# A change to a kernel

A Trainium2 kernel in Tile for eight cores. Each change is traced through the code before it is run; then its result is given, and at the end why.

## The inputs

From the reference program:

~~~python
D_MODEL = 1024
BATCH = 1
SEQ = 512
DEPTH = 2
CTX_LEN = 256
GRID_W = 64
EPS = 1e-6
A_HEADS = 4
A_QK_DIM = 64
A_V_DIM = 2 * A_QK_DIM
A_WIDTH = A_HEADS * A_V_DIM
ROPE_FREQS = A_QK_DIM // 4
ROPE_BASE = 10000.0
Q_BLOCK = 128
B_WIDTH = D_MODEL - A_WIDTH
B_GROUPS = 4
B_GROUP_CH = B_WIDTH // B_GROUPS
B_CHUNK = 128
EV_IN = 3 * A_WIDTH + 2 * B_WIDTH
EV_SPLITS = [A_WIDTH, 2 * A_WIDTH, 3 * A_WIDTH, 3 * A_WIDTH + B_WIDTH]
CONV_WIDTH = 31
N_KEYS = 128
N_EXPERTS = N_KEYS * N_KEYS
PEER_HEADS = 8
PEER_KEY_DIM = 128
PEER_TOPK = 16
PEER_TOKEN_BLOCK = 128
N_EVEN = (DEPTH + 1) // 2
N_ODD = DEPTH // 2
kernel_name = "hybrid_diffattn_gmlp_conformer_peer_dit"
_drawn_inputs = setup_float32
def setup_float32(seed: int = 0) -> dict:
    key = jax.random.key(0)
    ks = iter(jax.random.split(key, 32))
    def nrm(shape, scale):
        return jax.random.normal(next(ks), shape, jnp.float32) * scale
    D = D_MODEL
    return {
        'x': nrm((BATCH, SEQ, D), 1.0),
        'c': nrm((BATCH, D), 1.0),
        'ctx': nrm((BATCH, CTX_LEN, D), 1.0),
        'c_ctx': nrm((D,), 1.0),
        'ada_w': nrm((DEPTH, D, 6 * D), D ** -0.5),
        'ada_b': nrm((DEPTH, 6 * D), 0.02),
        'ev_w_in': nrm((N_EVEN, D, EV_IN), D ** -0.5),
        'ev_w_out': nrm((N_EVEN, A_WIDTH + B_WIDTH, D), (A_WIDTH + B_WIDTH) ** -0.5),
        'ev_q_gain': 1.0 + nrm((N_EVEN, A_QK_DIM), 0.05),
        'ev_k_gain': 1.0 + nrm((N_EVEN, A_QK_DIM), 0.05),
        'ev_lam': nrm((N_EVEN, 4, A_QK_DIM), 0.1),
        'ev_subln_g': 1.0 + nrm((N_EVEN, A_V_DIM), 0.05),
        'ev_vnorm_g': 1.0 + nrm((N_EVEN, B_WIDTH), 0.05),
        'ev_vnorm_b': nrm((N_EVEN, B_WIDTH), 0.02),
        'ev_sgu_w': nrm((N_EVEN, B_GROUPS, B_CHUNK, B_CHUNK), B_CHUNK ** -0.5),
        'ev_sgu_b': 1.0 + nrm((N_EVEN, B_GROUPS, B_CHUNK), 0.05),
        'od_pw1_w': nrm((N_ODD, D, 2 * D), D ** -0.5),
        'od_pw1_b': nrm((N_ODD, 2 * D), 0.02),
        'od_dw_w': nrm((N_ODD, CONV_WIDTH, D), CONV_WIDTH ** -0.5),
        'od_dw_b': nrm((N_ODD, D), 0.02),
        'od_ln_g': 1.0 + nrm((N_ODD, D), 0.05),
        'od_ln_b': nrm((N_ODD, D), 0.02),
        'od_pw2_w': nrm((N_ODD, D, D), D ** -0.5),
        'od_pw2_b': nrm((N_ODD, D), 0.02),
        'peer_wq': nrm((DEPTH, D, PEER_HEADS * 2 * PEER_KEY_DIM), D ** -0.5),
        'peer_keys': nrm((DEPTH, PEER_HEADS, 2, N_KEYS, PEER_KEY_DIM), PEER_KEY_DIM ** -0.5),
        'peer_down': nrm((DEPTH, N_EXPERTS, D), D ** -0.5),
        'peer_up': nrm((DEPTH, N_EXPERTS, D), PEER_HEADS ** -0.5),
    }
def setup_float32(seed=0):
    import zlib
    import numpy as np
    out = dict(_drawn_inputs(seed))
    spreads = {}
    factors = {'ev_q_gain': 4.748,
     'ev_k_gain': 4.454,
     'ev_vnorm_b': 3.445,
     'od_pw1_b': 6.762,
     'od_dw_b': 4.88,
     'od_ln_g': 3.077,
     'od_ln_b': 6.589,
     'od_pw2_b': 4.6}
    for name, (base, spread) in spreads.items():
        noise = np.random.default_rng([zlib.crc32(name.encode()), seed]).standard_normal(out[name].shape)
        drawn = base * np.exp(spread * noise) if base else spread * noise
        out[name] = __import__('jax').numpy.asarray(drawn.astype(out[name].dtype))
    for name, factor in factors.items():
        out[name] = (out[name] * factor).astype(out[name].dtype)
    return out
def setup_inputs():
    return {k: jnp.asarray(v).astype(jnp.bfloat16) for k, v in setup_float32(0).items()}
~~~

## The kernel

This version passes the check below. Parts that the changes do not touch are left out, as marked.

~~~python
import math
import numpy as np
import concourse.bass as bass
import concourse.tile as tile
from concourse import mybir
from concourse.masks import make_identity
from concourse.kernels.custom_comms.mesh import (
    tile_mesh_allgather_device,
    tile_mesh_alltoall_device,
)
RG = [list(range(8))]
F32 = mybir.dt.float32
BF = mybir.dt.bfloat16
I32 = mybir.dt.int32
AF = mybir.ActivationFunctionType
OP = mybir.AluOpType
AX = mybir.AxisListType
CORES = ("core_a", "core_b", "hbm")
EPS = 1e-6
ds = bass.ds
def input_shard_spec():
    return {
        "c": (None, CORES),
        "c_ctx": (CORES,),
        "ada_w": (None, CORES, None),
        "ev_sgu_w": (None, None, "hbm", None),
        "ev_sgu_b": (None, None, "hbm"),
# ... lines 28 to 33 stand in the diff
    n = np.arange(512)
    inv = 10000.0 ** (-np.arange(16, dtype=np.float32) / 16)
    ang = np.stack([(n // 64)[:, None] * inv, (n % 64)[:, None] * inv], 1)
    cos, sin = np.cos(ang), np.sin(ang)
    C = np.ones((768, 2, 2, 16), np.float32)
    S = np.zeros((768, 2, 2, 16), np.float32)
    C[:512, :, 0], C[:512, :, 1] = cos, cos
    S[:512, :, 0], S[:512, :, 1] = -sin, sin
    t = np.stack([C.reshape(768, 64), S.reshape(768, 64)], 1)
    return np.ascontiguousarray(t.reshape(6, 128, 128).transpose(1, 0, 2)).astype(np.float32)
# ... lines 44 to 47 left out
    for a0, na, nb in RECTS:
        for a in range(a0, a0 + na):
            for b in range(nb):
                out.append(a * 16 + b)
    return np.array(out, np.int64)
# ... lines 53 to 59 stand in the diff
        tmp = sb.tile([128, 8, 64], F32, name="tmp")
        rst = sb.tile([128, 64], F32, name="rst")
        def mm1(dt=F32):
            return ps.tile([128, 512 if dt == F32 else 1024], dt, name="mm", tag="mm", bufs=4)
        def big(shape, name):
            return sb.tile(shape, BF, name=name, tag="S16", bufs=4)
        pid = nc.sync.partition_id()
        vpid = nc.vector.partition_id()
        mxg = tc.sbuf_pool(name="mxp", bufs=1)
        mx_ = mxg.__enter__()
        cc = mx_.tile([128, 2], BF, name="cc")
        dma(out=cc[:, 0:1], in_=ins["c"][0].rearrange("(p o) -> p o", o=1))
        dma(out=cc[:, 1:2], in_=ins["c_ctx"].rearrange("(p o) -> p o", o=1))
        ada = sb.tile([128, 2, 6144], BF, name="ada", tag="W", bufs=1)
        dma(out=ada[:, 0, 0:2048], in_=ins["ada_w"][0, :, 0:2048])
        bias_n = mx_.tile([96, 128], BF, name="bias_n")
        dma(out=bias_n[:], in_=ins["ada_b"].rearrange("l (k f) -> (l k) f", f=128))
        xr = big([128, 6, 1024], "xr")
        xv = ins["x"][0].rearrange("(t p) d -> p t d", p=128)
        cv = ins["ctx"][0].rearrange("(t p) d -> p t d", p=128)
        for t in range(4):
            dma(out=xr[:, t], in_=xv[:, t])
# ... lines 82 to 122 stand in the diff
        V.memset(ones[:], 1.0)
        eps = sb.tile([128, 1], F32, name="eps")
        V.memset(eps[:], EPS)
        iota_i = sb.tile([128, 128, 16], BF, name="iota_i")
        G.iota(iota_i[:], pattern=[[1, 128], [0, 16]], base=0, channel_multiplier=0, allow_small_or_imprecise_dtypes=True)
        iota_a = sb.tile([128, 16, 16], BF, name="iota_a")
        G.iota(iota_a[:], pattern=[[1, 16], [0, 16]], base=0, channel_multiplier=0, allow_small_or_imprecise_dtypes=True)
        iota_k = sb.tile([128, 128], I32, name="iota_k")
        G.iota(iota_k[:], pattern=[[1, 128]], base=0, channel_multiplier=0)
        codes = sb.tile([128, NC_], I32, name="codes")
        off = 0
        for a0, na, nb in RECTS:
            G.iota(codes[:, off:off + na * nb], pattern=[[16, na], [1, nb]], base=a0 * 16, channel_multiplier=0)
            off += na * nb
        th = mx_.tile([128, 2], F32, name="th")
        S.activation(th[:], cc[:], AF.Tanh, scale=0.5)
        V.scalar_tensor_tensor(out=th[:], in0=th[:], scalar=1.0, in1=cc[:], op0=OP.add, op1=OP.mult)
        sc_ = mx_.tile([128, 2], BF, name="sc_")
        V.tensor_scalar(out=sc_[:], in0=th[:], scalar1=0.5, scalar2=None, op0=OP.mult)
        pb = mm1(BF)
        T.transpose(pb[:, 0:96], bias_n[:], ident[0:96, 0:96])
        biasT = sb.tile([128, 96], F32, name="biasT")
        V.tensor_copy(out=biasT[:], in_=pb[:, 0:96])
        pa = mm1()
# ... lines 147 to 153 stand in the diff
        V.tensor_reduce(out=m0[:].rearrange("p a b -> p (a b)"), in_=mar[:].rearrange("p r f -> p f r"), axis=AX.X, op=OP.add)
        V.tensor_tensor(out=m0[:], in0=m0[:], in1=biasT[:, 0:16].unsqueeze(2).to_broadcast([128, 16, 2]), op=OP.add)
        V.tensor_scalar(out=m0[:, 8:16], in0=m0[:, 8:16], scalar1=1.0, scalar2=None, op0=OP.add)
        ssq = mx_.tile([128, 6], F32, name="ssq")
        junk = mx_.tile([128, 1024], BF, name="junk", tag="pr", bufs=2)
        for t in range(6):
            S.activation(junk[:], xr[:, t], AF.Square, accum_out=ssq[:, t:t + 1])
        rs = mx_.tile([128, 6], F32, name="rs")
        S.activation(rs[:], ssq[:], AF.Sqrt, scale=1.0 / 1024, bias=eps[:])
        V.reciprocal(out=rs[:], in_=rs[:])
        for t in range(6):
            V.tensor_scalar(out=xr[:, t], in0=xr[:, t], scalar1=rs[:, t:t + 1], scalar2=None, op0=OP.mult)
        hT = big([128, 8, 768], "hT")
        for c in range(8):
            pt = mm1(BF)
            for t in range(6):
                T.transpose(pt[:, t * 128:(t + 1) * 128], xr[:, t, c * 128:(c + 1) * 128], ident[:])
            if c % 2:
                S.activation(hT[:, c, 0:512], pt[:, 0:512], AF.Identity, scale=m0[:, 8 + c, 0:1], bias=m0[:, c, 0:1])
                S.activation(hT[:, c, 512:768], pt[:, 512:768], AF.Identity, scale=m0[:, 8 + c, 1:2], bias=m0[:, c, 1:2])
            else:
                V.tensor_scalar(out=hT[:, c, 0:512], in0=pt[:, 0:512], scalar1=m0[:, 8 + c, 0:1], scalar2=m0[:, c, 0:1], op0=OP.mult, op1=OP.add)
                V.tensor_scalar(out=hT[:, c, 512:768], in0=pt[:, 512:768], scalar1=m0[:, 8 + c, 1:2], scalar2=m0[:, c, 1:2], op0=OP.mult, op1=OP.add)
        hch = mx_.tile([128, 8, 128], BF, name="hch")
        V.tensor_copy(out=hch[:], in_=hT[:, :, ds((vpid // 2) * 128, 128)])
        hown = mx_.tile([128, 8, 64], BF, name="hown")
        V.tensor_copy(out=hown[:], in_=hT[:, :, ds(vpid * 64, 64)])
# ... lines 181 to 184 left out
        V.tensor_copy(out=xT[:].rearrange("p c n -> p (c n)"), in_=px[:, 0:512])
# ... lines 186 to 190 left out
        V.tensor_copy(out=mb[:], in_=pm[:, 0:80])
# ... lines 192 to 194 left out
        V.tensor_reduce(out=m1[:], in_=mbr[:].rearrange("p r f -> p f r"), axis=AX.X, op=OP.add)
        V.tensor_tensor(out=m1[:], in0=m1[:], in1=biasT[:, 16:96], op=OP.add)
# ... lines 197 to 203 left out
        vecs = sb.tile([128, 63], F32, name="vecs")
        V.tensor_copy(out=vecs[:], in_=pv[:, 0:63])
        psg = mm1(BF)
        for g in range(4):
            T.transpose(psg[:, g * 64:(g + 1) * 64], sguw[:, g], ident[0:64, 0:64])
        sguT = mx_.tile([128, 4, 64], BF, name="sguT")
        V.tensor_copy(out=sguT[:].rearrange("p g n -> p (g n)"), in_=psg[:, 0:256])
        prs = mm1()
        T.matmul(prs[0:1, 0:256], lhsT=ones[:, 0:1], rhs=sguT[:].rearrange("p g n -> p (g n)"), start=True, stop=True)
        rsum = mx_.tile([1, 4, 64], BF, name="rsum")
        V.tensor_copy(out=rsum[:].rearrange("p g n -> p (g n)"), in_=prs[0:1, 0:256])
        lp = mx_.tile([128, 2, 64], F32, name="lp")
        V.tensor_tensor(out=lp[:], in0=lamt[:].rearrange("p (a b) e -> p a b e", b=2)[:, :, 0], in1=lamt[:].rearrange("p (a b) e -> p a b e", b=2)[:, :, 1], op=OP.mult)
        l2 = mx_.tile([128, 2], F32, name="l2")
        V.tensor_reduce(out=l2[:], in_=lp[:], axis=AX.X, op=OP.add)
        S.activation(l2[:], l2[:], AF.Exp)
        neglam = mx_.tile([128, 1], F32, name="neglam")
        lam_init = 0.8 - 0.6 * math.exp(-0.0)
        V.tensor_tensor(out=neglam[:], in0=l2[:, 1:2], in1=l2[:, 0:1], op=OP.subtract)
        V.tensor_scalar(out=neglam[:], in0=neglam[:], scalar1=-lam_init, scalar2=None, op0=OP.add)
        Cg = mx_.tile([128, 6, 2, 64], F32, name="Cg")
        Sg = mx_.tile([128, 6, 2, 64], F32, name="Sg")
        for j in range(2):
            V.tensor_tensor(out=Cg[:, :, j], in0=rope[:, :, 0], in1=gains[:, j].unsqueeze(1).to_broadcast([128, 6, 64]), op=OP.mult)
            for h in range(2):
# ... lines 229 to 243 stand in the diff
        for t in range(6):
            pq = mm1()
            for c in range(8):
                T.matmul(pq[:, 0:256], lhsT=hT[:, c, t * 128:(t + 1) * 128], rhs=wqkv[:, c], start=(c == 0), stop=(c == 7))
            S.copy(out=qkv[:, t].rearrange("p a b -> p (a b)"), in_=pq[:, 0:128])
            V.tensor_copy(out=vt[:, t], in_=pq[:, 128:256])
        sq = rope
# ... lines 251 to 253 left out
        V.tensor_tensor(out=sq[:], in0=qkv[:], in1=qkv[:], op=OP.mult)
        V.tensor_reduce(out=r12[:], in_=sq[:].rearrange("p t j e -> p (t j) e"), axis=AX.X, op=OP.add)
        S.activation(r12[:], r12[:], AF.Sqrt, scale=1.0 / 64, bias=eps[:])
        V.reciprocal(out=r12[:], in_=r12[:])
        V.tensor_tensor(out=qkv[:].rearrange("p t j e -> p (t j) e"), in0=qkv[:].rearrange("p t j e -> p (t j) e"),
                        in1=r12[:].unsqueeze(2).to_broadcast([128, 12, 64]), op=OP.mult)
# ... lines 260 to 262 left out
        for h in range(2):
            V.tensor_tensor(out=swv[:, :, h], in0=qv[:, :, 1 - h], in1=sgv[:, :, h], op=OP.mult)
        V.tensor_tensor(out=sq[:], in0=qkv[:], in1=Cg[:], op=OP.mult)
        V.tensor_tensor(out=qh[:], in0=sq[:], in1=sw[:], op=OP.add)
        qT = mx_.tile([64, 512], BF, name="qT")
        kT = mx_.tile([64, 768], BF, name="kT")
        ptq = mm1(BF)
        for t in range(4):
            T.transpose(ptq[0:64, t * 128:(t + 1) * 128], qh[:, t, 0], ident[:])
        S.copy(out=qT[:], in_=ptq[0:64, 0:512])
        ptk = mm1(BF)
# ... lines 274 to 280 stand in the diff
            pss = acc2()
            sv = pss[:].rearrange("p a b -> p (a b)")
            T.matmul(sv[:, 0:512], lhsT=qT[:, t * 128:(t + 1) * 128], rhs=kT[:, 0:512], start=True, stop=True)
            T.matmul(sv[:, 512:768], lhsT=qT[:, t * 128:(t + 1) * 128], rhs=kT[:, 512:768], start=True, stop=True)
            V.tensor_reduce(out=mx[:, t:t + 1], in_=sv[:, 0:768], axis=AX.X, op=OP.max)
            V.tensor_scalar(out=mx[:, t:t + 1], in0=mx[:, t:t + 1], scalar1=-0.125, scalar2=None, op0=OP.mult)
            pr = mx_.tile([128, 768], BF, name="pr", tag="pr", bufs=2)
            S.activation(pr[:], sv[:, 0:768], AF.Exp, scale=0.125, bias=mx[:, t:t + 1], accum_out=sm[:, t:t + 1])
            V.reciprocal(out=sm[:, t:t + 1], in_=sm[:, t:t + 1])
            V.tensor_scalar(out=pr[:], in0=pr[:], scalar1=sm[:, t:t + 1], scalar2=None, op0=OP.mult)
            ppt = mm1(BF)
            for k in range(6):
                T.transpose(ppt[:, k * 128:(k + 1) * 128], pr[:, k * 128:(k + 1) * 128], ident[:])
            V.tensor_copy(out=PT[:, :, t * 128:(t + 1) * 128], in_=ppt[:, 0:768].rearrange("p (k n) -> p k n", k=6))
        po = mm1()
        for k in range(6):
            T.matmul(po[:], lhsT=vt[:, k], rhs=PT[:, k], start=(k == 0), stop=(k == 5))
        oT = mx_.tile([128, 8, 64], BF, name="oT")
        S.copy(out=oT[:].rearrange("p s n -> p (s n)"), in_=po[:])
        oR = mx_.tile([128, 8, 64], BF, name="oR")
        tile_mesh_alltoall_device(tc, oR[:], oT[:], replica_groups=RG)
# ... lines 302 to 306 left out
        V.bn_stats(out=bst[:], in_=pvg[:])
        mv = mx_.tile([128, 2], F32, name="mv")
        V.bn_aggr(out=mv[:], in_=bst[:])
        rv = mx_.tile([128, 1], F32, name="rv")
        S.activation(rv[:], mv[:, 1:2], AF.Sqrt, bias=eps[:])
        V.reciprocal(out=rv[:], in_=rv[:])
        vh = mx_.tile([128, 512], BF, name="vh")
        V.tensor_scalar(out=vh[:], in0=pvg[:], scalar1=mv[:, 0:1], scalar2=rv[:], op0=OP.subtract, op1=OP.mult)
        pmx = mm1()
        for g in range(4):
            T.matmul(pmx[:, g * 64:(g + 1) * 64], lhsT=vh[:, g * 128:(g + 1) * 128], rhs=sguT[:, g], start=True, stop=True)
        for g in range(4):
            o = pmx[:, 256 + g * 64:256 + (g + 1) * 64]
            T.matmul(o, lhsT=vnb[:, g * 128:(g + 1) * 128], rhs=rsum[:, g], start=True, stop=False)
            T.matmul(o, lhsT=ones[0:1, :], rhs=sgub[:, g], start=False, stop=True)
        pu = mm1()
        for g in range(4):
            for c in range(8):
                T.matmul(pu[:, g * 64:(g + 1) * 64], lhsT=wvg[:, c, g * 128:(g + 1) * 128], rhs=hown[:, c], start=(c == 0), stop=(c == 7))
        mixt = mx_.tile([128, 4, 64], F32, name="mixt")
        V.tensor_tensor(out=mixt[:], in0=pmx[:, 0:256].rearrange("p (g n) -> p g n", g=4), in1=vecs[:, 59:63].unsqueeze(2).to_broadcast([128, 4, 64]), op=OP.mult)
        V.tensor_tensor(out=mixt[:], in0=mixt[:], in1=pmx[:, 256:512].rearrange("p (g n) -> p g n", g=4), op=OP.add)
        V.tensor_tensor(out=catT[:, 4:8], in0=mixt[:], in1=pu[:, 0:256].rearrange("p (g n) -> p g n", g=4), op=OP.mult)
        def rstd_of(out, in_, scale):
            S.activation(out, in_, AF.Sqrt, scale=scale, bias=eps[:])
# ... lines 332 to 338 stand in the diff
        T.matmul(pn[:, 0:256], lhsT=ones[:], rhs=o2[:].rearrange("p h n -> p (h n)"), start=True, stop=True)
        rr = mx_.tile([128, 4, 64], F32, name="rr")
        rstd_of(rr[:].rearrange("p h n -> p (h n)"), pn[:, 0:256], 1.0 / 128)
        sub8 = mx_.tile([128, 1], F32, name="sub8")
        V.tensor_scalar(out=sub8[:], in0=vecs[:, 58:59], scalar1=1.0 - lam_init, scalar2=None, op0=OP.mult)
        V.scalar_tensor_tensor(out=catT[:, 0:4], in0=od[:], scalar=sub8[:], in1=rr[:], op0=OP.mult, op1=OP.mult)
        def proj(w, src):
            py = mm1()
            for d in range(8):
                for f in range(8):
                    T.matmul(py[:, d * 64:(d + 1) * 64], lhsT=w[:, f, d * 128:(d + 1) * 128], rhs=src[:, f], start=(f == 0), stop=(f == 7))
            return py[:].rearrange("p (d n) -> p d n", d=8)
        def colb(ap, n=64):
            return ap.unsqueeze(2).to_broadcast([128, ap.shape[1], n])
        y = proj(wo, catT)
# ... lines 354 to 359 stand in the diff
            V.tensor_tensor(out=tmp[:], in0=xT[:], in1=colb(mod(l, ish + 1)), op=OP.mult)
            pss = mm1()
            for c in range(8):
                T.matmul(pss[:, 0:64], lhsT=ones[:], rhs=x2[:, c], start=(c == 0), stop=(c == 7))
            rstd_of(rst[:], pss[:, 0:64], 1.0 / 1024)
            V.tensor_tensor(out=tmp[:], in0=tmp[:], in1=rst[:].unsqueeze(1).to_broadcast([128, 8, 64]), op=OP.mult)
            V.tensor_tensor(out=hb[:], in0=tmp[:], in1=colb(mod(l, ish)), op=OP.add)
        hall_bufs = {}
        def gather_h(hb):
# ... lines 369 to 414 stand in the diff
            v16 = pp.tile([128, 8, 16], F32, name="v16", tag="v16", bufs=1)
            for j in range(8):
                V.max(out=v16[:, j, 0:8], in_=sc[:, j])
            for j in range(8):
# ... lines 419 to 421 left out
            ii = pp.tile([128, 8, 16], I32, name="ii", tag="ii", bufs=1)
            V.tensor_scalar(out=ii[:], in0=v16[:].bitcast(I32), scalar1=127, scalar2=None, op0=OP.bitwise_and)
            fi = pp.tile([128, 4, 2, 16], BF, name="fi", tag="fi", bufs=1)
            V.tensor_copy(out=fi[:].rearrange("p h s k -> p (h s) k"), in_=ii[:])
            vv = v16[:].rearrange("p (h s) k -> p h s k", s=2)
            cand = pp.tile([128, 4, NC_], F32, name="cand", tag="cand", bufs=1)
            off = 0
            for a0, na, nb in RECTS:
                V.tensor_tensor(out=cand[:, :, off:off + na * nb].rearrange("p h (a b) -> p h a b", a=na),
                                in0=vv[:, :, 0, a0:a0 + na].unsqueeze(3).to_broadcast([128, 4, na, nb]),
                                in1=vv[:, :, 1, 0:nb].unsqueeze(2).to_broadcast([128, 4, na, nb]), op=OP.add)
                off += na * nb
            V.scalar_tensor_tensor(out=cand[:].bitcast(I32), in0=cand[:].bitcast(I32), scalar=-256,
                                   in1=codes[:].unsqueeze(1).to_broadcast([128, 4, NC_]), op0=OP.bitwise_and, op1=OP.bitwise_or)
            t16 = pp.tile([128, 4, 16], F32, name="t16", tag="t16", bufs=1)
# ... lines 437 to 442 left out
            gt = pp.tile([128, 4, 16], F32, name="gt", tag="gt", bufs=1)
            V.tensor_tensor(out=gt[:], in0=t16[:], in1=t16[:, :, 0:1].to_broadcast([128, 4, 16]), op=OP.subtract)
            S.activation(gt[:], gt[:], AF.Exp)
            ab = pp.tile([128, 2, 4, 16], I32, name="ab", tag="ab", bufs=1)
            V.tensor_scalar(out=ab[:, 0], in0=t16[:].bitcast(I32), scalar1=4, scalar2=15, op0=OP.logical_shift_right, op1=OP.bitwise_and)
# ... lines 448 to 480 stand in the diff
                    V.tensor_tensor(out=dst[:], in0=iota_i[:], in1=selT[:, s, tg * 16:(tg + 1) * 16].unsqueeze(1).to_broadcast([128, 128, 16]), op=OP.is_equal)
                V.tensor_tensor(out=A[:], in0=A[:], in1=selT[:, 2, tg * 16:(tg + 1) * 16].unsqueeze(1).to_broadcast([128, 128, 16]), op=OP.mult)
                Gs = pp.tile([128, 128, 16], BF, name="Gs", tag="Gs", bufs=2)
                for q in range(4):
                    pg = mm1()
                    pgv = pg[:].rearrange("p (i j) -> p i j", j=4)
                    for j in range(4):
# ... lines 488 to 498 stand in the diff
            for p4 in range(4):
                pa_ = acc2()
                for e in range(16):
                    for dd in range(2):
                        d = p4 * 2 + dd
                        T.matmul(pa_[:, dd], lhsT=up[:, e, d * 128:(d + 1) * 128], rhs=act[:, e], start=(e == 0), stop=(e == 15))
                os_ = pp.tile([128, 8, 2, 64], BF, name="os", tag="Gs", bufs=2)
                S.copy(out=os_[:, :, 0], in_=pa_[:, 0].rearrange("p (s n) -> p s n", s=8))
                V.tensor_copy(out=os_[:, :, 1], in_=pa_[:, 1].rearrange("p (s n) -> p s n", s=8))
                or_ = pp.tile([128, 8, 128], BF, name="or", tag="or", bufs=2)
                tile_mesh_alltoall_device(tc, or_[:], os_[:].rearrange("p s d n -> p s (d n)"), replica_groups=RG)
                pr_ = mm1()
                for r in range(8):
                    T.matmul(pr_[:, 0:128], lhsT=ident[:], rhs=or_[:, r], start=(r == 0), stop=(r == 7))
                c0 = p4 * 2
                V.tensor_tensor(out=tmp[:, c0:c0 + 2], in0=pr_[:, 0:128].rearrange("p (d n) -> p d n", d=2), in1=colb(g2[:, c0:c0 + 2]), op=OP.mult)
                if not last:
                    V.tensor_tensor(out=xT[:, c0:c0 + 2], in0=xT[:, c0:c0 + 2], in1=tmp[:, c0:c0 + 2], op=OP.add)
                else:
                    xf = pp.tile([128, 2, 64], BF, name="xf", tag="xf", bufs=2)
                    V.tensor_tensor(out=xf[:], in0=xT[:, c0:c0 + 2], in1=tmp[:, c0:c0 + 2], op=OP.add)
                    pf = mm1(BF)
                    for dd in range(2):
                        T.transpose(pf[0:64, dd * 128:(dd + 1) * 128], xf[:, dd], ident[:])
                    xo = pp.tile([64, 256], BF, name="xo", tag="xo", bufs=2)
                    V.tensor_copy(out=xo[:], in_=pf[0:64, 0:256])
# ... lines 525 to 543 stand in the diff
        zp = cv_.tile([128, 544], BF, name="zp")
        V.memset(zp[:, 0:15], 0.0)
        V.memset(zp[:, 527:544], 0.0)
        pab = acc2()
        for j in range(2):
            for d in range(8):
                T.matmul(pab[:, j], lhsT=pw1[:, d, j * 128:(j + 1) * 128], rhs=ha[:, :, d, :], start=(d == 0), stop=(d == 7))
# ... lines 551 to 557 stand in the diff
        for k in range(31):
            T.matmul(pz[:], lhsT=diag[:, k], rhs=zp[:, k:k + 512], start=(k == 0), stop=(k == 30))
        zs = cv_.tile([128, 8, 64], BF, name="zs")
        S.activation(zs[:].rearrange("p s n -> p (s n)"), pz[:], AF.Identity, bias=vecs[:, 31:32])
# ... lines 562 to 568 stand in the diff
        for c in range(8):
            T.matmul(pst[:, 64:128], lhsT=ones[:], rhs=z2[:, c], start=(c == 0), stop=(c == 7))
        mean = cv_.tile([128, 64], F32, name="mean")
        var = cv_.tile([128, 64], F32, name="var")
        m2 = cv_.tile([128, 64], F32, name="m2")
        V.tensor_scalar(out=mean[:], in0=pst[:, 0:64], scalar1=1.0 / 1024, scalar2=None, op0=OP.mult)
        V.tensor_tensor(out=m2[:], in0=mean[:], in1=mean[:], op=OP.mult)
        V.scalar_tensor_tensor(out=var[:], in0=pst[:, 64:128], scalar=1.0 / 1024, in1=m2[:], op0=OP.mult, op1=OP.subtract)
        V.tensor_scalar(out=var[:], in0=var[:], scalar1=0.0, scalar2=None, op0=OP.max)
        rstd_of(rst[:], var[:], 1.0)
        V.tensor_tensor(out=tmp[:], in0=zr[:], in1=mean[:].unsqueeze(1).to_broadcast([128, 8, 64]), op=OP.subtract)
        V.tensor_tensor(out=tmp[:], in0=tmp[:], in1=rst[:].unsqueeze(1).to_broadcast([128, 8, 64]), op=OP.mult)
        V.tensor_tensor(out=tmp[:], in0=tmp[:], in1=colb(vecs[:, 34:42]), op=OP.mult)
        V.tensor_tensor(out=tmp[:], in0=tmp[:], in1=colb(vecs[:, 42:50]), op=OP.add)
        tz = cv_.tile([128, 8, 64], F32, name="tz")
        S.activation(tz[:], tmp[:], AF.Tanh, scale=0.5)
        V.tensor_scalar(out=tz[:], in0=tz[:], scalar1=0.5, scalar2=0.5, op0=OP.mult, op1=OP.add)
        zf = cv_.tile([128, 8, 64], BF, name="zf")
        V.tensor_tensor(out=zf[:], in0=tz[:], in1=tmp[:], op=OP.mult)
        y = proj(pw2, zf)
        V.tensor_tensor(out=tmp[:], in0=y, in1=colb(vecs[:, 50:58]), op=OP.add)
        V.tensor_tensor(out=tmp[:], in0=tmp[:], in1=colb(mod(1, 2)), op=OP.mult)
# ... lines 591 to 594 stand in the diff
~~~

## The check

Each version is built for the chip and then run in the instruction-level simulator with its race detector on. The run must end, and the outputs must be finite and agree with the reference within bounds. A version can fail by a data race, a semaphore race, a deadlock, NaN or inf, wrong values, a read of memory that it has not written, or a refusal by the build. The simulator fills memory that was never written with NaN and refuses most reads of bytes that still belong to an earlier tile. Tile gives a tile its slot at its first write; tiles of one tag take their slots in the order in which the code first writes them, while other ready work may be reordered; a deadlock over slots is found when the kernel is built.

## Change 1, to the kernel above

~~~diff
--- before.py
+++ after.py
@@ -28,6 +28,8 @@
         "od_dw_w": (None, None, CORES),
         "od_dw_b": (None, CORES),
         "peer_down": (None, CORES, None),
+        "peer_wq": (None, None, CORES),
+        "peer_keys": (None, CORES, None, None, None),
         "peer_up": (None, CORES, None),
     }
 def rope_tables():
@@ -53,7 +55,13 @@
 def kernel(tc, ins, outs):
     nc = tc.nc
     V, S, G, T = nc.vector, nc.scalar, nc.gpsimd, nc.tensor
-    dma = nc.sync.dma_start
+    def dma(out, in_, after=None):
+        d = nc.sync.dma_start(out=out, in_=in_)
+        if after is not None:
+            tc.add_manual_dep(d.ins, after.ins.name, mybir.DependencyInfo(mybir.DependencyClass.Sync, mybir.DependencyReason.DATA), reason="paced load")
+        return d
+    ms = tc.manual_schedule(engines={mybir.EngineType.SP})
+    ms.__enter__()
     with tc.sbuf_pool(name="sb", bufs=1) as sb, tc.psum_pool(name="ps", bufs=1) as ps:
         def acc2():
             return ps.tile([128, 2, 512], F32, name="acc", tag="acc", bufs=2)
@@ -82,41 +90,6 @@
         for t in range(2):
             dma(out=xr[:, 4 + t], in_=cv[:, t])
         xown = mx_.tile([64, 1024], BF, name="xown", tag="pr", bufs=2)
-        dma(out=xown[:], in_=ins["x"][0, ds(pid * 64, 64), :])
-        wv_ = ins["ev_w_in"][0].rearrange("(c p) f -> p c f", p=128)
-        wqkv = sb.tile([128, 8, 256], BF, name="wqkv", tag="w4k", bufs=1)
-        dma(out=wqkv[:, :, 0:64], in_=wv_[:, :, ds(pid * 64, 64)])
-        dma(out=wqkv[:, :, 64:128], in_=wv_[:, :, ds(pid * 64 + 512, 64)])
-        dma(out=wqkv[:, :, 128:256], in_=wv_[:, :, ds((pid // 2) * 128 + 1024, 128)])
-        rope = mx_.tile([128, 6, 2, 64], F32, name="rope")
-        dma(out=rope[:], in_=nc.inline_tensor(rope_tables(), name="rope_tab")[:].rearrange("p t (s e) -> p t s e", s=2))
-        gains = mx_.tile([128, 2, 64], BF, name="gains")
-        dma(out=gains[:, 0], in_=ins["ev_q_gain"][0:1, :].to_broadcast([128, 64]))
-        dma(out=gains[:, 1], in_=ins["ev_k_gain"][0:1, :].to_broadcast([128, 64]))
-        lamt = mx_.tile([128, 4, 64], BF, name="lamt")
-        dma(out=lamt[:], in_=ins["ev_lam"][0:1].to_broadcast([128, 4, 64]))
-        vecs_n = mx_.tile([63, 128], BF, name="vecs_n")
-        dma(out=vecs_n[0:31, :], in_=ins["od_dw_w"][0])
-        dma(out=vecs_n[31:32, :], in_=ins["od_dw_b"][0:1])
-        dma(out=vecs_n[32:33, :], in_=ins["od_pw1_b"][0:1, ds(pid * 128, 128)])
-        dma(out=vecs_n[33:34, :], in_=ins["od_pw1_b"][0:1, ds(pid * 128 + 1024, 128)])
-        dma(out=vecs_n[34:42, :], in_=ins["od_ln_g"][0].rearrange("(k f) -> k f", f=128))
-        dma(out=vecs_n[42:50, :], in_=ins["od_ln_b"][0].rearrange("(k f) -> k f", f=128))
-        dma(out=vecs_n[50:58, :], in_=ins["od_pw2_b"][0].rearrange("(k f) -> k f", f=128))
-        dma(out=vecs_n[58:59, :], in_=ins["ev_subln_g"][0:1])
-        dma(out=vecs_n[59:63, :], in_=ins["ev_vnorm_g"][0].rearrange("(k f) -> k f", f=128))
-        vnb = mx_.tile([1, 512], BF, name="vnb")
-        dma(out=vnb[:], in_=ins["ev_vnorm_b"][0:1])
-        sgub = mx_.tile([1, 4, 64], BF, name="sgub")
-        dma(out=sgub[:], in_=ins["ev_sgu_b"][0:1])
-        sguw = mx_.tile([64, 4, 128], BF, name="sguw")
-        dma(out=sguw[:], in_=ins["ev_sgu_w"][0].rearrange("g p q -> p g q"))
-        dma(out=ada[:, 0, 2048:6144], in_=ins["ada_w"][0, :, 2048:6144])
-        dma(out=ada[:, 1], in_=ins["ada_w"][1])
-        wvg = big([128, 8, 1024], "wvg")
-        dma(out=wvg[:], in_=wv_[:, :, 1536:2560])
-        wo = big([128, 8, 1024], "wo")
-        dma(out=wo[:], in_=ins["ev_w_out"][0].rearrange("(c p) f -> p c f", p=128))
         ident = sb.tile([128, 128], BF, name="ident")
         make_identity(nc, ident[:])
         ones = sb.tile([128, 128], BF, name="ones")
@@ -147,7 +120,66 @@
         for k in range(16):
             T.matmul(pa[:, 2 * k:2 * k + 2], lhsT=ada[:, 0, k * 128:(k + 1) * 128], rhs=sc_[:], start=True, stop=True)
         ma = mx_.tile([128, 32], F32, name="ma")
-        V.tensor_copy(out=ma[:], in_=pa[:, 0:32])
+        i_ma = V.tensor_copy(out=ma[:], in_=pa[:, 0:32])
+        wv_ = ins["ev_w_in"][0].rearrange("(c p) f -> p c f", p=128)
+        wqkv = sb.tile([128, 8, 256], BF, name="wqkv", tag="w4k", bufs=1)
+        dma(out=wqkv[:, :, 0:64], in_=wv_[:, :, ds(pid * 64, 64)], after=i_ma)
+        dma(out=wqkv[:, :, 64:128], in_=wv_[:, :, ds(pid * 64 + 512, 64)])
+        dma(out=wqkv[:, :, 128:256], in_=wv_[:, :, ds((pid // 2) * 128 + 1024, 128)])
+        rope = mx_.tile([128, 6, 2, 64], F32, name="rope")
+        dma(out=rope[:], in_=nc.inline_tensor(rope_tables(), name="rope_tab")[:].rearrange("p t (s e) -> p t s e", s=2))
+        gains = mx_.tile([128, 2, 64], BF, name="gains")
+        dma(out=gains[:, 0], in_=ins["ev_q_gain"][0:1, :].to_broadcast([128, 64]))
+        dma(out=gains[:, 1], in_=ins["ev_k_gain"][0:1, :].to_broadcast([128, 64]))
+        dma(out=xown[:], in_=ins["x"][0, ds(pid * 64, 64), :])
+        dma(out=ada[:, 0, 2048:6144], in_=ins["ada_w"][0, :, 2048:6144])
+        dma(out=ada[:, 1], in_=ins["ada_w"][1])
+        wvg = big([128, 8, 1024], "wvg")
+        wgv = wv_[:, :, 1536:2560]
+        for j in range(2):
+            dma(out=wvg[:, :, 512 - 512 * j:1024 - 512 * j], in_=wgv[:, :, 512 - 512 * j:1024 - 512 * j])
+        lamt = mx_.tile([128, 4, 64], BF, name="lamt")
+        dma(out=lamt[:], in_=ins["ev_lam"][0:1].to_broadcast([128, 4, 64]))
+        vecs_n = mx_.tile([63, 128], BF, name="vecs_n")
+        dma(out=vecs_n[0:31, :], in_=ins["od_dw_w"][0])
+        dma(out=vecs_n[31:32, :], in_=ins["od_dw_b"][0:1])
+        dma(out=vecs_n[32:33, :], in_=ins["od_pw1_b"][0:1, ds(pid * 128, 128)])
+        dma(out=vecs_n[33:34, :], in_=ins["od_pw1_b"][0:1, ds(pid * 128 + 1024, 128)])
+        dma(out=vecs_n[34:42, :], in_=ins["od_ln_g"][0].rearrange("(k f) -> k f", f=128))
+        dma(out=vecs_n[42:50, :], in_=ins["od_ln_b"][0].rearrange("(k f) -> k f", f=128))
+        dma(out=vecs_n[50:58, :], in_=ins["od_pw2_b"][0].rearrange("(k f) -> k f", f=128))
+        dma(out=vecs_n[58:59, :], in_=ins["ev_subln_g"][0:1])
+        dma(out=vecs_n[59:63, :], in_=ins["ev_vnorm_g"][0].rearrange("(k f) -> k f", f=128))
+        vnb = mx_.tile([1, 512], BF, name="vnb")
+        dma(out=vnb[:], in_=ins["ev_vnorm_b"][0:1])
+        sgub = mx_.tile([1, 4, 64], BF, name="sgub")
+        dma(out=sgub[:], in_=ins["ev_sgu_b"][0:1])
+        sguw = mx_.tile([64, 4, 128], BF, name="sguw")
+        dma(out=sguw[:], in_=ins["ev_sgu_w"][0].rearrange("g p q -> p g q"))
+        wo = big([128, 8, 1024], "wo")
+        wo_v = ins["ev_w_out"][0].rearrange("(c p) f -> p c f", p=128)
+        for j in range(4):
+            dma(out=wo[:, j * 2:j * 2 + 2], in_=wo_v[:, j * 2:j * 2 + 2])
+        def load_router(l):
+            wq = sb.tile([128, 8, 256], BF, name="wq", tag="wq", bufs=2)
+            keys_n = sb.tile([128, 2, 128], BF, name="keys_n", tag="keys_n", bufs=2)
+            dma(out=wq[:], in_=ins["peer_wq"][l].rearrange("(c p) f -> p c f", p=128))
+            dma(out=keys_n[:], in_=ins["peer_keys"][l, 0].rearrange("p k d -> k p d"))
+            return wq, keys_n
+        def load_wd(l, hf, after=None):
+            src = ins["peer_down"][l].rearrange("(e p) d -> p e d", p=128)
+            st = big([128, 8, 1024], "wdn")
+            for j in range(4):
+                e = hf * 8 + j * 2
+                dma(out=st[:, j * 2:j * 2 + 2], in_=src[:, e:e + 2], after=after)
+                after = None
+            return st
+        def load_up(l, up, js, after=None):
+            src = ins["peer_up"][l].rearrange("(e p) d -> p e d", p=128)
+            for j in js:
+                dma(out=up[:, j * 2:j * 2 + 2], in_=src[:, j * 2:j * 2 + 2], after=after)
+                after = None
+        router0 = load_router(0)
         mar = mx_.tile([128, 8, 32], F32, name="mar", tag="pr", bufs=2)
         tile_mesh_allgather_device(tc, mar[:], ma[:], "R p f -> S p R f", replica_groups=RG)
         m0 = sb.tile([128, 16, 2], F32, name="m0")
@@ -229,15 +261,12 @@
                 gsw = gains[:, j].rearrange("p (a h f) -> p a h f", a=2, h=2)[:, :, 1 - h].unsqueeze(1).to_broadcast([128, 6, 2, 16])
                 V.tensor_tensor(out=Sg[:, :, j].rearrange("p t (a h f) -> p t a h f", a=2, h=2)[:, :, :, h],
                                 in0=rope[:, :, 1].rearrange("p t (a h f) -> p t a h f", a=2, h=2)[:, :, :, h], in1=gsw, op=OP.mult)
-        def load_keys(l):
-            keysT = sb.tile([128, 16, 128], BF, name="keysT", tag="keysT", bufs=1)
-            keys_n = sb.tile([128, 16, 128], BF, name="keys_n", tag="w4k", bufs=1)
-            dma(out=keys_n[:], in_=ins["peer_keys"][l].rearrange("h p k d -> k (h p) d"))
-            for hf in range(2):
-                pk = mm1(BF)
-                for j in range(8):
-                    T.transpose(pk[:, j * 128:(j + 1) * 128], keys_n[:, hf * 8 + j], ident[:])
-                S.copy(out=keysT[:, hf * 8:hf * 8 + 8].rearrange("p a b -> p (a b)"), in_=pk[:])
+        def make_keys(keys_n):
+            keysT = sb.tile([128, 2, 128], BF, name="keysT", tag="keysT", bufs=2)
+            pk = mm1(BF)
+            for j in range(2):
+                T.transpose(pk[:, j * 128:(j + 1) * 128], keys_n[:, j], ident[:])
+            S.copy(out=keysT[:].rearrange("p a b -> p (a b)"), in_=pk[:, 0:256])
             return keysT
         qkv = mx_.tile([128, 6, 2, 64], F32, name="qk")
         vt = mx_.tile([128, 6, 128], BF, name="vt")
@@ -274,7 +303,9 @@
         for t in range(6):
             T.transpose(ptk[0:64, t * 128:(t + 1) * 128], qh[:, t, 1], ident[:])
         V.tensor_copy(out=kT[:], in_=ptk[0:64, 0:768])
-        PT = big([128, 6, 512], "PT")
+        wdA0 = load_wd(0, 0)
+        wdB0 = load_wd(0, 1)
+        PT = sb.tile([128, 6, 512], BF, name="PT", tag="ha", bufs=1)
         mx = mx_.tile([128, 4], F32, name="mx")
         sm = mx_.tile([128, 4], F32, name="sm")
         for t in range(4):
@@ -332,7 +363,7 @@
             V.reciprocal(out=out, in_=out)
         od = mx_.tile([128, 4, 64], F32, name="od")
         oRv = oR[:].rearrange("p (h c) n -> p h c n", c=2)
-        V.scalar_tensor_tensor(out=od[:], in0=oRv[:, :, 1], scalar=neglam[:], in1=oRv[:, :, 0], op0=OP.mult, op1=OP.add)
+        i_od = V.scalar_tensor_tensor(out=od[:], in0=oRv[:, :, 1], scalar=neglam[:], in1=oRv[:, :, 0], op0=OP.mult, op1=OP.add)
         o2 = mx_.tile([128, 4, 64], BF, name="o2")
         S.activation(o2[:], od[:], AF.Square)
         pn = mm1()
@@ -354,6 +385,8 @@
         V.tensor_tensor(out=tmp[:], in0=y, in1=colb(mod(0, 2)), op=OP.mult)
         V.tensor_tensor(out=xT[:], in0=xT[:], in1=tmp[:], op=OP.add)
         mxg.__exit__(None, None, None)
+        up0 = sb.tile([128, 16, 1024], BF, name="up", tag="W", bufs=1)
+        load_up(0, up0, range(4), after=i_od)
         def modulate(l, ish, hb):
             x2 = sb.tile([128, 8, 64], BF, name="x2", tag="x2", bufs=1)
             S.activation(x2[:], xT[:], AF.Square)
@@ -369,46 +402,41 @@
             ha = sb.tile([128, 8, 8, 64], BF, name="ha", tag="ha", bufs=1)
             tile_mesh_allgather_device(tc, ha[:].rearrange("p r c n -> p r (c n)"), hb[:].rearrange("p c n -> p (c n)"), "R p f -> S p R f", replica_groups=RG)
             return ha
-        def load_wd(l, wdT):
-            src = ins["peer_down"][l].rearrange("(e p) d -> p e d", p=128)
-            for e2 in range(8):
-                st = sb.tile([128, 2, 1024], BF, name="wdst", tag="wdst", bufs=2)
-                dma(out=st[:], in_=src[:, e2 * 2:e2 * 2 + 2])
-                for q in range(2):
-                    e = e2 * 2 + q
-                    pt = mm1(BF)
-                    for d in range(8):
-                        T.transpose(pt[:, d * 128:(d + 1) * 128], st[:, q, d * 128:(d + 1) * 128], ident[:])
-                    dst = wdT[:, :, e * 128:(e + 1) * 128]
-                    if e % 2:
-                        S.copy(out=dst, in_=pt[:].rearrange("p (d n) -> p d n", d=8))
-                    else:
-                        V.tensor_copy(out=dst, in_=pt[:].rearrange("p (d n) -> p d n", d=8))
-        def peer(l, last):
-            keysT = load_keys(l)
-            wq = sb.tile([128, 8, 2048], BF, name="wq", tag="W", bufs=1)
-            dma(out=wq[:], in_=ins["peer_wq"][l].rearrange("(c p) f -> p c f", p=128))
+        def make_wdT(stages):
             wdT = sb.tile([128, 8, 2048], BF, name="wdT", tag="wdT", bufs=1)
-            load_wd(l, wdT)
+            for e in range(16):
+                st = stages[e // 8]
+                pt = mm1(BF)
+                for d in range(8):
+                    T.transpose(pt[:, d * 128:(d + 1) * 128], st[:, e % 8, d * 128:(d + 1) * 128], ident[:])
+                dst = wdT[:, :, e * 128:(e + 1) * 128]
+                if e % 2:
+                    S.copy(out=dst, in_=pt[:].rearrange("p (d n) -> p d n", d=8))
+                else:
+                    V.tensor_copy(out=dst, in_=pt[:].rearrange("p (d n) -> p d n", d=8))
+            return wdT
+        def peer(l, last, router, wd, up, hooks):
+            wq, keys_n = router
             hb = sb.tile([128, 8, 64], BF, name="hb", tag="hb", bufs=1)
             modulate(l, 3, hb)
             ha = gather_h(hb)
-            qTt = pp.tile([128, 16, 64], BF, name="qTt", tag="qTt", bufs=1)
-            for hf in range(2):
+            keysT = make_keys(keys_n)
+            wdT = make_wdT(wd)
+            qTt = pp.tile([128, 2, 512], BF, name="qTt", tag="qTt", bufs=1)
+            for p in range(2):
                 pq = mm1()
-                for j in range(8):
-                    hp = hf * 8 + j
-                    for c in range(8):
-                        T.matmul(pq[:, j * 64:(j + 1) * 64], lhsT=wq[:, c, hp * 128:(hp + 1) * 128], rhs=hb[:, c], start=(c == 0), stop=(c == 7))
-                S.copy(out=qTt[:, hf * 8:hf * 8 + 8].rearrange("p a b -> p (a b)"), in_=pq[:])
-            up = sb.tile([128, 16, 1024], BF, name="up", tag="W", bufs=1)
-            dma(out=up[:], in_=ins["peer_up"][l].rearrange("(e p) d -> p e d", p=128))
+                for c in range(8):
+                    T.matmul(pq[:], lhsT=wq[:, c, p * 128:(p + 1) * 128], rhs=ha[:, :, c, :], start=(c == 0), stop=(c == 7))
+                if p == 0:
+                    i_q = S.copy(out=qTt[:, p], in_=pq[:])
+                else:
+                    V.tensor_copy(out=qTt[:, p], in_=pq[:])
+            hooks["q"](i_q)
             psc = acc2()
             scv = psc[:].rearrange("p a (b k) -> p (a b) k", k=128)
-            for hg in range(2):
-                for j in range(8):
-                    hp = hg * 8 + j
-                    T.matmul(scv[hg * 64:(hg + 1) * 64, j], lhsT=qTt[:, hp], rhs=keysT[:, hp], start=True, stop=True)
+            for t in range(4):
+                for p in range(2):
+                    T.matmul(scv[:, t * 2 + p], lhsT=qTt[:, p, t * 128:(t + 1) * 128], rhs=keysT[:, p], start=True, stop=True)
             sc = pp.tile([128, 8, 128], F32, name="sc", tag="r4k", bufs=2)
             V.scalar_tensor_tensor(out=sc[:].bitcast(I32), in0=scv.bitcast(I32), scalar=-128, in1=iota_k[:].unsqueeze(1).to_broadcast([128, 8, 128]),
                                    op0=OP.bitwise_and, op1=OP.bitwise_or)
@@ -448,33 +476,38 @@
             V.tensor_scalar(out=ab[:, 1], in0=t16[:].bitcast(I32), scalar1=15, scalar2=None, op0=OP.bitwise_and)
             abf = pp.tile([128, 2, 4, 16], BF, name="abf", tag="abf", bufs=1)
             V.tensor_copy(out=abf[:], in_=ab[:])
-            sel = pp.tile([128, 3, 4, 16], BF, name="sel", tag="sel", bufs=1)
+            sel = pp.tile([128, 4, 3, 16], BF, name="sel", tag="sel", bufs=1)
             for s in range(2):
                 oh = pp.tile([128, 4, 16, 16], BF, name="oh", tag="r4k", bufs=2)
                 V.tensor_tensor(out=oh[:], in0=iota_a[:].unsqueeze(1).to_broadcast([128, 4, 16, 16]),
                                 in1=abf[:, s].unsqueeze(2).to_broadcast([128, 4, 16, 16]), op=OP.is_equal)
                 V.tensor_tensor(out=oh[:], in0=oh[:], in1=fi[:, :, s].unsqueeze(3).to_broadcast([128, 4, 16, 16]), op=OP.mult)
                 with nc.allow_low_precision("one-hot sum of small integers"):
-                    V.tensor_reduce(out=sel[:, s], in_=oh[:].rearrange("p h a k -> p h k a"), axis=AX.X, op=OP.add)
+                    V.tensor_reduce(out=sel[:, :, s], in_=oh[:].rearrange("p h a k -> p h k a"), axis=AX.X, op=OP.add)
             gs = pp.tile([128, 4], F32, name="gs", tag="gs", bufs=1)
             V.tensor_reduce(out=gs[:], in_=gt[:], axis=AX.X, op=OP.add)
             V.reciprocal(out=gs[:], in_=gs[:])
-            V.tensor_tensor(out=sel[:, 2], in0=gt[:], in1=gs[:].unsqueeze(2).to_broadcast([128, 4, 16]), op=OP.mult)
-            pst = mm1(BF)
-            for hg in range(2):
-                r = slice(hg * 64, hg * 64 + 64)
-                for s in range(3):
-                    T.transpose(pst[r, s * 64:(s + 1) * 64], sel[r, s].rearrange("p h k -> p (h k)"), ident[r, r])
+            V.tensor_tensor(out=sel[:, :, 2], in0=gt[:], in1=gs[:].unsqueeze(2).to_broadcast([128, 4, 16]), op=OP.mult)
+            sel2 = pp.tile([128, 4, 2, 48], BF, name="sel2", tag="sel2", bufs=1)
+            V.tensor_copy(out=sel2[:], in_=sel[:].rearrange("p t s k -> p t (s k)").unsqueeze(2).to_broadcast([128, 4, 2, 48]))
+            selr = pp.tile([128, 8, 48], BF, name="selr", tag="selr", bufs=1)
+            tile_mesh_alltoall_device(tc, selr[:], sel2[:].rearrange("p t x f -> p (t x) f"), replica_groups=RG)
+            act = big([128, 16, 512], "act")
+            Gr = big([128, 4, 8, 16, 16], "Gr")
+            a5 = act[:].rearrange("p e (r t n) -> p t e r n", r=8, t=4)
             selT = pp.tile([128, 3, 64], BF, name="selT", tag="selT", bufs=1)
-            V.tensor_copy(out=selT[:].rearrange("p s n -> p (s n)"), in_=pst[:, 0:192])
-            act = big([128, 16, 512], "act")
-            for e in range(16):
+            def down(e):
                 pd = mm1()
                 for d in range(8):
                     T.matmul(pd[:], lhsT=wdT[:, d, e * 128:(e + 1) * 128], rhs=ha[:, :, d, :], start=(d == 0), stop=(d == 7))
-                S.activation(act[:, e], pd[:], AF.Gelu)
-            Gr = big([128, 4, 8, 16, 16], "Gr")
-            for tg in range(4):
+                return S.activation(act[:, e], pd[:], AF.Gelu)
+            def recv_sel():
+                pst = mm1(BF)
+                srv = selr[:].rearrange("p h (s k) -> p s h k", s=3)
+                for s in range(3):
+                    T.transpose(pst[:, s * 128:(s + 1) * 128], srv[:, s], ident[:])
+                V.tensor_copy(out=selT[:], in_=pst[:, 0:384].rearrange("p (s n) -> p s n", s=3)[:, :, ds((vpid % 2) * 64, 64)])
+            def gates(tg):
                 A = pp.tile([128, 128, 16], BF, name="A", tag="r4k", bufs=2)
                 B = pp.tile([128, 128, 16], BF, name="B", tag="r4k", bufs=2)
                 for dst, s in ((A, 0), (B, 1)):
@@ -488,11 +521,26 @@
                         T.matmul(pgv[:, :, j], lhsT=B[:, :, q * 4 + j], rhs=A[:, :, q * 4 + j], start=True, stop=True)
                     S.copy(out=Gs[:, :, q * 4:(q + 1) * 4], in_=pgv)
                 tile_mesh_alltoall_device(tc, Gr[:, tg].rearrange("p r i n -> p r (i n)"), Gs[:].rearrange("p (s i) n -> p s (i n)", s=8), replica_groups=RG)
-            for e in range(16):
-                a4 = act[:, e].rearrange("p (r t n) -> p r t n", r=8, t=4)
-                for tg in range(4):
-                    pass
-                V.tensor_tensor(out=a4, in0=a4, in1=Gr[:, :, :, e].rearrange("p t r n -> p r t n"), op=OP.mult)
+            def gate_act(tg):
+                V.tensor_tensor(out=a5[:, tg], in0=a5[:, tg], in1=Gr[:, tg].rearrange("p r e n -> p e r n"), op=OP.mult)
+            with tc.manual_schedule(engines={mybir.EngineType.PE}):
+                for e in range(11):
+                    i_dn = down(e)
+                    if e == 2:
+                        hooks["down"](i_dn)
+                recv_sel()
+                for e in (11, 12):
+                    down(e)
+                gates(0)
+                down(13)
+                gates(1)
+                down(14)
+                down(15)
+                gates(2)
+                gates(3)
+            hooks["gates"]()
+            for tg in range(4):
+                gate_act(tg)
             g2 = mod(l, 5)
             if last:
                 xal = sb.tile([64, 8, 1024], BF, name="xa", tag="S16", bufs=4)
@@ -525,19 +573,31 @@
                     xa = xal[:, :, p4 * 256:(p4 + 1) * 256]
                     tile_mesh_allgather_device(tc, xa, xo[:], "R p f -> S p R f", replica_groups=RG)
                     dma(out=outs[0][0].rearrange("(r n) d -> n r d", n=64)[:, :, p4 * 256:(p4 + 1) * 256], in_=xa)
+        st = {}
+        def h0_down(i):
+            st["router1"] = load_router(1)
+            pw1 = st["pw1"] = sb.tile([128, 8, 256], BF, name="pw1", tag="w4k", bufs=1)
+            p1 = ins["od_pw1_w"][0].rearrange("(c p) f -> p c f", p=128)
+            dma(out=pw1[:, :, 0:128], in_=p1[:, :, ds(pid * 128, 128)])
+            dma(out=pw1[:, :, 128:256], in_=p1[:, :, ds(pid * 128 + 1024, 128)])
+            pw2 = st["pw2"] = big([128, 8, 1024], "pw2")
+            p2 = ins["od_pw2_w"][0].rearrange("(c p) f -> p c f", p=128)
+            for j in range(4):
+                dma(out=pw2[:, j * 2:j * 2 + 2], in_=p2[:, j * 2:j * 2 + 2])
+            make_diag()
+        def make_diag():
+            diag = st["diag"] = sb.tile([128, 31, 128], BF, name="diag", tag="S16", bufs=4)
+            for k in range(31):
+                G.tensor_scalar(out=diag[:, k], in0=ident[:], scalar1=vecs[:, k:k + 1], scalar2=None, op0=OP.mult)
         with tc.sbuf_pool(name="pp0", bufs=1, reuse_waits="tile") as pp:
-            peer(0, False)
+            peer(0, False, router0, (wdA0, wdB0), up0, {
+                "q": lambda i: load_up(0, up0, range(4, 8), after=i),
+                "down": h0_down,
+                "gates": lambda: st.update(wdA1=load_wd(1, 0)),
+            })
         cvg = tc.sbuf_pool(name="cvp", bufs=1, reuse_waits="tile")
         cv_ = cvg.__enter__()
-        pw1 = sb.tile([128, 8, 256], BF, name="pw1", tag="w4k", bufs=1)
-        p1 = ins["od_pw1_w"][0].rearrange("(c p) f -> p c f", p=128)
-        dma(out=pw1[:, :, 0:128], in_=p1[:, :, ds(pid * 128, 128)])
-        dma(out=pw1[:, :, 128:256], in_=p1[:, :, ds(pid * 128 + 1024, 128)])
-        pw2 = big([128, 8, 1024], "pw2")
-        dma(out=pw2[:], in_=ins["od_pw2_w"][0].rearrange("(c p) f -> p c f", p=128))
-        diag = sb.tile([128, 31, 128], BF, name="diag", tag="S16", bufs=4)
-        for k in range(31):
-            V.tensor_scalar(out=diag[:, k], in0=ident[:], scalar1=vecs[:, k:k + 1], scalar2=None, op0=OP.mult)
+        pw1, pw2, diag = st["pw1"], st["pw2"], st["diag"]
         hb = sb.tile([128, 8, 64], BF, name="hb", tag="hb", bufs=1)
         modulate(1, 0, hb)
         ha = gather_h(hb)
@@ -551,7 +611,8 @@
         sg = cv_.tile([128, 512], F32, name="sg")
         hbias = cv_.tile([128, 1], F32, name="hbias")
         V.tensor_scalar(out=hbias[:], in0=vecs[:, 33:34], scalar1=0.5, scalar2=None, op0=OP.mult)
-        S.activation(sg[:], pab[:, 1], AF.Tanh, scale=0.5, bias=hbias[:])
+        i_sg = S.activation(sg[:], pab[:, 1], AF.Tanh, scale=0.5, bias=hbias[:])
+        wdB1 = load_wd(1, 1, after=i_sg)
         V.tensor_scalar(out=sg[:], in0=sg[:], scalar1=0.5, scalar2=0.5, op0=OP.mult, op1=OP.add)
         V.scalar_tensor_tensor(out=zp[:, 15:527], in0=pab[:, 0], scalar=vecs[:, 32:33], in1=sg[:], op0=OP.add, op1=OP.mult)
         pz = mm1()
@@ -562,7 +623,9 @@
         zr = cv_.tile([128, 8, 64], BF, name="zr")
         tile_mesh_alltoall_device(tc, zr[:], zs[:], replica_groups=RG)
         z2 = cv_.tile([128, 8, 64], BF, name="z2")
-        S.activation(z2[:], zr[:], AF.Square)
+        i_z2 = S.activation(z2[:], zr[:], AF.Square)
+        up1 = sb.tile([128, 16, 1024], BF, name="up", tag="W", bufs=1)
+        load_up(1, up1, range(4), after=i_z2)
         pst = mm1()
         for c in range(8):
             T.matmul(pst[:, 0:64], lhsT=ones[:], rhs=zr[:, c], start=(c == 0), stop=(c == 7))
@@ -591,4 +654,9 @@
         V.tensor_tensor(out=xT[:], in0=xT[:], in1=tmp[:], op=OP.add)
         cvg.__exit__(None, None, None)
         with tc.sbuf_pool(name="pp1", bufs=1, reuse_waits="tile") as pp:
-            peer(1, True)
+            peer(1, True, st["router1"], (st["wdA1"], wdB1), up1, {
+                "q": lambda i: load_up(1, up1, range(4, 8), after=i),
+                "down": lambda i: None,
+                "gates": lambda: None,
+            })
+        ms.__exit__(None, None, None)
~~~

### Trace

1. Hunks, in order.
 - Shard spec: `peer_wq` split on its last axis, `peer_keys` on its head axis.
 - `dma` becomes a wrapper with `after`; an SP manual schedule opens.
 - Early loads are removed and reinserted behind `i_ma`: `wqkv` (w4k), `rope`, `gains`, `xown` (tag pr), `ada` rest (tag W), `wvg`, `wo` (S16). `load_router`, `load_wd` and `load_up` are added.
 - `load_keys` becomes `make_keys`, two transposes.
 - `wdA0`, `wdB0` take S16; `PT` moves to tag ha.
 - `i_od`; `up0` (tag W) loads after it.
 - `make_wdT`, `qTt`, `scv` are rewritten for one head and 512 tokens.
 - `sel` is reordered; `sel2`, `selr` and a new all-to-all are added; `selT` is cut at `vpid % 2`; PE order is fixed.
 - `h0_down`, `make_diag` on GpSimd, hooks.
 - `wdB1`, `up1`, peer 1 arguments, `ms` exit.

2. Shards. `peer_wq` has 8*2*128 = 2048 columns; one eighth is 256, one head. `wq` [128, 8, 256] takes [1024, 256] through `"(c p) f -> p c f"`. `peer_keys[l, 0]` is [2, 128, 128], rearranged to [128, 2, 128]. Column order is head, side, key dim, as the old `hp * 128` index used. The shapes close.

3. Does `i_ma` depend on a load now queued behind it? It reads `pa`, made from `ada[:, 0, k * 128:(k + 1) * 128]` with k up to 15, so columns 0:2048, and from `sc_`, from `cc`. Those loads, plus `bias_n` and `xr`, precede it on SP. `ident` and `ones` need no DMA. No cycle. The other paced loads wait on `i_od`, `i_q`, `i_sg`, `i_z2`, all taken from instructions already written, so none looks forward.

4. Moved reads. `xown` is declared early and written after `i_ma`; the `xT` copy from `px` comes later. Tag pr with two slots: `xown`, then `mar`, then `junk`. `junk` needs one release; `mar` ends at the `m0` reduce, which needs neither `junk` nor `rs`. Closed. `gains`, `rope`, `lamt`, `vecs_n`, `sguw` are all loaded above their first printed use. `wvg` is loaded in halves 512:1024 then 0:512, and `wo` in four pieces of two rows: full cover.

5. S16, four slots, in first-write order: `xr`, `wvg`, `wo`, `hT`, `wdA0`, `wdB0`, `act`, `pw2`, `diag`, `Gr`, `wdA1`, `wdB1`, `act`, `Gr`, `xal`.
 - The first four fill the slots. `wdA0` needs `xr`, last read by the `hT` transposes. `wdB0` needs `hT`, last read in print by the qkv matmuls, `hch` and `hown`, all written above `load_wd(0, 0)`; the later `pu` reads `hown`.
 - `act` starts at `down(0)`, after `make_wdT` and after `proj(wo, catT)`. The slots of `wvg`, `wo`, `wdA0`, `wdB0` become free, enough for `act`, `pw2`, `diag`, `Gr`.

6. Can `wdA1` stall for ever? At `hooks["gates"]()` the live tiles are `act`, `pw2`, `diag`, `Gr`. The DMA waits for `Gr`, whose last readers are `gate_act(0..3)`, printed after the hook but on VectorE. They need the four gate all-to-alls and `act`, all of which precede the hook. Nothing behind `wdA1` on SP feeds them, even if the collectives use SP. The wait ends.

7. Afterwards: peer 0's `act` is freed by the `pa_` matmuls, and `wdB1` takes it. `diag` is freed by `pz`, `pw2` by `proj(pw2, zf)`, giving peer 1's `act` and `Gr`; `wdA1` and `wdB1` are freed by `make_wdT`, giving `xal`. No fifth live tile.

8. Other tags. W: `ada`, `up0`, `up1`. `ada` ends at the layer modulation matmuls, whose lines are partly left out, but `m1` is formed well above `up0`. `up1` waits for peer 0's `pa_` matmuls, which precede it. `ha` is 8 KiB, and `PT` is 6*512*2 = 6 KiB, ending at `po` before `gather_h`. w4k holds `wqkv`, then `pw1`, 4 KiB each. Space in sb: `wq` +8 KiB, `keys_n` +1, `keysT` 4 to 1, `wdst` -8: a net fall of 2 KiB. In pp, `sel2` and `selr` add 768 bytes each. The sum shrinks.

9. Router maths. `pq` is 128 by 512 from `rhs=ha[:, :, c, :]`, token = r*64+n, one 2 KiB bank. Scores: `scv[:, t * 2 + p]`; for t=0 columns 0 and 1, t=1 columns 2 and 3 of the first bank, t=3 columns 6 and 7 of the second. Four groups share a bank with `start=True` each. The Trainium skill's PSUM page says the clear touches bits and not data; each group is a single closed matmul on its own columns, so nothing is lost. `"p (h s) k"` then reads h=t, s=p, matching.

10. Selection exchange. `sel[:, :, s]` is [128, 4, 16], the shape reduced. `sel2` repeats tile t for x=0,1, so chunk t*2+x goes to core t*2+x. Core 5 owns tokens 320..383, which are tile 2, half 1; it gets chunk 5 from each head's core. `selr[:, h]` is head h, 128 tokens, 3*16 values. The transpose gives row h*16+k, column token, and `ds((vpid % 2) * 64, 64)` takes columns 64..127 for core 5. All of `pst[:, 0:384]` is written first. Values agree with the old `selT` row order, hg*64+h*16+k.

11. Is `T.transpose(pst[:, s * 128:(s + 1) * 128], srv[:, s], ident[:])` legal? The input is [128, 8, 16] with steps 48 and 1; the old one was flattened. The SBUF page says later dims are element steps along a partition, so the hardware form is legal, and other matmuls take stepped operands (`B[:, :, q * 4 + j]`) and multi-dim `rhs`. Whether the builder compares ranks is not printed; this remains a residual H risk. The bf16 PSUM output has unit step and an even length of 128, so the two-slot rule for narrow transposes is kept. The PSUM read at a register offset of 0 or 64 bf16 elements is element aligned.

12. PE order: `down` 0..10, `recv_sel`, 11, 12, `gates(0)`, 13, `gates(1)`, 14, 15, `gates(2)`, `gates(3)`. `recv_sel` waits for `selr`, which comes from `sc` through VectorE; the `scv` matmuls stand before the block, so PE does not wait on itself. The mm tiles rotate over four slots, evacuated by ScalarE or VectorE in the same code order. A and B fill r4k; `gates(1)` waits for `gates(0)`'s matmuls, earlier on PE. `Gs` has two slots.

13. `gate_act(tg)`: `act` split as r=8, t=4, n=16, token r*64+t*16+n; `Gr[:, tg]` as r, e, n permuted to e, r, n. Three free dims on both sides, equal shapes. Every tg is covered once, after all 16 `down` calls write `act`.

14. `diag` on GpSimd: `ident` and `vecs` are SBUF, so its lack of a PSUM port does not matter. The 31 writes cover `diag` before `pz`, with waits supplied by Tile. `pw2`, `pw1` and `router1` come through `st`, filled inside peer 0, before their use. `up0` halves: j 0..3 and 4..7, all 16 rows.

15. Weighing. No certain fault was found. The riskiest new access is the `wdA1` load into a full S16 tag, closed by `gate_act` releasing `Gr` without help from SP. Remaining doubts are the three-dim transpose operand and the manual schedules' builder behaviour. Forecast: it passes.

Verdict before the run: it passes the check (chance of passing: 77 in 100).

### Result

The version was refused by the build.

~~~text
AssertionError: matmul: the stationary operand (lhsT) lowers to [[384, 128], [48, 8], [1, 16]], which must be a [K, M] pattern with exactly one free dimension (got 3 dims including the partition dim); slice or rearrange lhsT so its free dims merge (the compiler back end: "RHS AP can only have one free dimension")
~~~

## Trying a fix

The message rejects a stationary operand that lowers to [[384, 128], [48, 8], [1, 16]]. `selr` is [128, 8, 48], so one partition row holds 8 * 48 = 384 elements. `srv[:, s]` in `recv_sel` takes 16 values from each of 8 heads, 48 elements apart. Since 16 is not 48, the two free dims cannot merge into one of 128. Step 11 met this line but accepted it from moving operands with several dims and from `B[:, :, q * 4 + j]`, which has one stepped free dim. The change set it off by replacing the flattened `sel[r, s]` input. The exchange needs chunks outermost, so a repair must gather each side's 8 runs into 128 adjacent values after receipt. A VectorE copy into an `r4k` slot does that without new space. The other printed stationary operands have one free dimension.

~~~diff
--- before.py
+++ after.py
@@ -504,7 +504,8 @@
             def recv_sel():
                 pst = mm1(BF)
-                srv = selr[:].rearrange("p h (s k) -> p s h k", s=3)
+                selc = pp.tile([128, 3, 8, 16], BF, name="selc", tag="r4k", bufs=2)
+                V.tensor_copy(out=selc[:], in_=selr[:].rearrange("p h (s k) -> p s h k", s=3))
                 for s in range(3):
-                    T.transpose(pst[:, s * 128:(s + 1) * 128], srv[:, s], ident[:])
+                    T.transpose(pst[:, s * 128:(s + 1) * 128], selc[:, s].rearrange("p h k -> p (h k)"), ident[:])
                 V.tensor_copy(out=selT[:], in_=pst[:, 0:384].rearrange("p (s n) -> p s n", s=3)[:, :, ds((vpid % 2) * 64, 64)])
             def gates(tg):
~~~

`selc[:, s]` merges to one free dim of 128 with step 1, in the same h, k order, so the refusal should go. The copy has three free dims on both sides and covers all 384 elements. `selc` takes 768 bytes of an existing 4 KiB `r4k` slot, after `oh` and before A and B, which need `selT` anyway; no cycle arises. What remains is whatever the early refusal hid: the register-offset PSUM read, the manual orders and total space. Chance of passing: 72 in 100.

The patched version passed the check.

The run confirms that the gathering copy removes the refusal and that no second fault was hidden behind it; the patched version was not run on a chip. The patch cures the fault for the check and keeps the whole change. It adds one VectorE copy between the exchange and the transposes. Sharing `r4k` adds no order that the first writes of A and B lack, since both need `selT`. A tile of its own would be another place for the copy. Gathering after receipt is also not the only repair, as "must" in the try has it: a separate exchange for each side into its own [128, 8, 16] tile would leave 128 adjacent values too, though that form was not run.

## Why change 1 failed

The deciding rule is that a stationary operand is a [K, M] pattern with exactly one free dimension, and the data input of `T.transpose` is held to it. The rule comes from the message, which quotes the compiler back end. Before the change, `sel` was laid out [128, 3, 4, 16], so each flattened input to the transpose was one unbroken run of 64 values, and the rule was kept.

On a chip. The build refuses this version, so no program exists and nothing reaches a chip.

The trace in hindsight. Step 11 quoted the failing line and gave the right steps, then called it legal. It stretched the SBUF page's statement that later dims are element steps along a partition into permission for any number of them. That statement settles which partitions an operand reads, which is a different question from how many free dims a stationary operand may have.

The nearest sign was in the replaced code: it flattened its input with `"p h k -> p (h k)"`, and every printed `lhsT` and transpose input of the passing kernel has one free dim after merging. The step did leave a residual refusal risk, which step 15 weighed as less likely than a pass.

Step 15 also put the main risk in the wrong place: it named the `wdA1` load as the riskiest new access, yet the patched version passes with that load unchanged.

To carry over. When a layout change makes a transpose or matmul take its stationary operand from a permuted view, write out the steps and counts and check that the free dims merge into one; several free dims on a moving operand are no evidence for it.
